# Decoder layer with top-k sparse attention, gated convolution and feed-forward blocks

A Trainium2 kernel in Tile, and a series of changes to it. Each change is traced through the code, then its result is given.

The kernel runs a decoder layer as a list of steps: index scores, attention and convolution projections, gates, branch products, the output projection and the feed-forward part. Weight chunks are loaded into four `wr` tiles and split into high and low F32R tiles of tags `wh` and `wl` by `advance`, which keeps at most `WHL = 4` such chunks with a use still to come. Attention runs in slices (`att_step`) laid over the gate steps and a few beside them, and a generator of top-k rounds on VectorE is drawn on after each step from `side_from` on. Later gates go through `gate_pair`, which forms two gates from shared block products held in PSUM tiles across several steps. Most activations share 28 slots of tag `k4`, PSUM tiles share 8 of tag `ps`, and Tile's tracked dependencies order the engines.

## The inputs

The reference program's inputs, by name, type and shape:

~~~text
x: float32 [1, 512, 1024]
p: float32 [1, 1, 512, 256]
ln_emb_g: float32 [1024]
ln_emb_b: float32 [1024]
w_in: float32 [1, 1024, 4808]
b_gate: float32 [1, 2, 1024]
kv_norm_g: float32 [1, 128]
w_uk: float32 [1, 8, 128, 64]
w_uv: float32 [1, 8, 128, 64]
k_idx_ln_g: float32 [1, 64]
k_idx_ln_b: float32 [1, 64]
mix_conv_w: float32 [1, 3, 512]
mix_conv_b: float32 [1, 512]
w_br_att: float32 [1, 512, 1024]
w_br_conv: float32 [1, 512, 1024]
w_o: float32 [1, 1024, 1024]
ln1_g: float32 [1, 1024]
ln1_b: float32 [1, 1024]
w_ffn_up: float32 [1, 1024, 5632]
ffn_conv_w: float32 [1, 3, 5632]
ffn_conv_b: float32 [1, 5632]
w_ffn_down: float32 [1, 2816, 1024]
w_ple_gate: float32 [1, 1024, 1024]
b_ple_gate: float32 [1, 1024]
w_ple: float32 [1, 256, 1024]
ln2_g: float32 [1, 1024]
ln2_b: float32 [1, 1024]
~~~

## The kernel

This version passes the check below. Parts that the changes do not touch are left out, as marked.

~~~python
from contextlib import ExitStack
import concourse.bass as bass
import concourse.tile as tile
from concourse import mybir
from concourse._compat import with_exitstack
from concourse.masks import make_identity
F32 = mybir.dt.float32
F32R = mybir.dt.float32r
AF = mybir.ActivationFunctionType
OP = mybir.AluOpType
P = 128
S = 512
D = 1024
NB = S // P
KC = D // P
H = 8
R = 128
DFF = 2816
NF = DFF // P
PLE = 256
EPS = 1e-5
ALPHA = 2.0 ** 0.25
TOPK = 128
SCALE = 64 ** -0.5
WSCALE = 8 ** -0.5
NONCAUSAL = -3.0e38
PICKED = -3.4e38
LIMIT = -3.3e38
DROP = -1.0e30
NV_GATE, NV_MW, NV_MB, NV_FW, NV_FB, NV_EG, NV_EB = 0, 16, 28, 32, 164, 208, 216
NV = 224
class Chunk:
# ... lines 33 to 40 left out
    def dma(self):
        if self.tile_of is not None:
            return
        self.raw = self.k.wpool.tile([P, 1024], F32, name=f"wr{self.n}", tag="wr", bufs=self.k.RAW)
        self.k.nc.sync.dma_start(self.raw[:, self.cols], self.src[:, self.cols])
    def split(self):
# ... lines 47 to 61 left out
        else:
            self.hi = k.wpool.tile([P, 1024], F32R, name=f"wh{self.n}", tag="wh", bufs=k.WHL)
            self.lo = k.wpool.tile([P, 1024], F32R, name=f"wl{self.n}", tag="wl", bufs=k.WHL)
# ... lines 65 to 71 left out
class Kern:
    RAW = 4
    WHL = 4
    LEAD = 3
    NK4 = 28
    SIDE_NS = 3600
    ATT_AT = (-2, 0, 3, 5, 7, 9, 12, 14)
    def __init__(self, ctx, tc, a, out):
        self.ctx, self.tc, self.nc, self.a, self.out = ctx, tc, tc.nc, a, out
        self._n = 0
        self.wpool = ctx.enter_context(tc.tile_pool(name="wpool", bufs=1))
        self.main = ctx.enter_context(tc.tile_pool(name="main", bufs=1))
        self.small = ctx.enter_context(tc.tile_pool(name="small", bufs=1))
        self.psum = ctx.enter_context(tc.tile_pool(name="psum", bufs=1, space=bass.MemoryType.PSUM))
        self.dram = ctx.enter_context(tc.tile_pool(name="dram", bufs=1, space=bass.MemoryType.DRAM))
# ... lines 87 to 90 left out
    def k4(self, name, dt=F32, shape=(P, 1024)):
        return self.main.tile(list(shape), dt, name=name, tag="k4", bufs=self.NK4)
    def new_hT(self, name):
        self.hTt = [self.main.tile([P, 4, 2, S], F32R, name=f"{name}{i}", tag="hT", bufs=2) for i in range(2)]
# ... lines 95 to 110 left out
    def k2(self, name, dt=F32, shape=(P, 512)):
        return self.main.tile(list(shape), dt, name=name, tag="k2", bufs=8)
    def ps(self, name):
        return self.psum.tile([P, 512], F32, name=f"{name}_{self.counter()}", tag="ps", bufs=8)
    def sm(self, name, shape, dt=F32, bufs=1):
        return self.small.tile(list(shape), dt, name=f"{name}_{self.counter()}", tag=name, bufs=bufs)
# ... lines 117 to 179 left out
    def setup(self):
# ... lines 181 to 194 left out
        embedding(1)
        for i in range(2):
            nc.sync.dma_start(self.wx_raw[i], wv[:, 4 * i:4 * i + 4])
        nc.sync.dma_start(self.xb[2], a["x"][2 * P:3 * P, :])
        self.wple2 = self.k4("wple2", F32, (P, 2, 512))
        nc.sync.dma_start(self.wple2, a["w_b"][9].rearrange("p (k n) -> p k n", k=2))
        nc.sync.dma_start(self.xb[3], a["x"][3 * P:4 * P, :])
        self.neghalf = self.sm("neghalf", [P, 1])
        nc.vector.memset(self.neghalf, -0.5)
        self.drop = self.sm("drop", [P, 1])
        nc.vector.memset(self.drop, DROP)
        self.ident = self.sm("ident", [P, P])
        make_identity(nc, self.ident)
        self.kvg = self.sm("kvg", [P, R])
        self.kig = self.sm("kig", [P, 64])
        self.kib = self.sm("kib", [P, 64])
        self.tri = self.k4("tri", F32, (P, S))
        nc.gpsimd.memset(self.tri, 0.0)
        nc.gpsimd.affine_select(self.tri[:, 384:], self.tri[:, 384:], pattern=[[-1, P]],
                                compare_op=OP.is_ge, fill=NONCAUSAL, base=0, channel_multiplier=1)
        self.madd = {0: self.sm("madd0", [P, P])}
        nc.gpsimd.memset(self.madd[0], 0.0)
        nc.gpsimd.affine_select(self.madd[0], self.madd[0], pattern=[[-1, P]],
                                compare_op=OP.is_ge, fill=DROP, base=0, channel_multiplier=1)
        for b in range(1, NB):
            self.madd[b] = self.sm(f"madd{b}", [P, (b + 1) * P])
    def start(self):
        nc, a = self.nc, self.a
        self.new_hT("hT")
        self.hdram = [self.dram.tile([P, D], F32, name=f"hsp{b}", tag=f"hsp{b}") for b in range(NB)]
        self.pwdram = [self.dram.tile([P, D], F32, name=f"psp{i}", tag=f"psp{i}") for i in range(3)]
# ... lines 226 to 229 left out
        def stats(b, halves=(0, 1)):
            if 0 in halves:
                rn[b] = self.sm("st", [P, 2, 6], bufs=4), self.sm("mv", [P, 2], bufs=4)
            self.ln_stats(self.xb[b], rn[b][0], halves)
        def aggr(b):
            st, mv = rn[b]
            nc.vector.bn_aggr(mv, st)
            rn[b] = mv, self.rstd(mv[:, 1:2])
        def norm(b):
            x, (mv, r) = self.xb[b], rn[b]
            nc.vector.tensor_scalar(x, x, mv[:, 0:1], r, op0=OP.subtract, op1=OP.mult)
        def norm_by_scalar(b):
            mv, r, nmr = self.ln_aggr(rn[b][0])
            nc.scalar.activation(self.xb[b], self.xb[b], AF.Identity, bias=nmr, scale=r)
        def behind(b):
            nc.gpsimd.tensor_tensor(self.sm("behind", [P, 1], bufs=2), self.xb[b][:, :1], self.neghalf, op=OP.mult)
        xT = {}
        def turn(b):
            g = b // 2
            if b % 2 == 0:
                xT[g] = [self.ps("xT") for _ in range(4)]
            for c in range(KC):
                at = c % 2 * 256 + b % 2 * P
                nc.tensor.transpose(xT[g][c // 2][:, at:at + P], self.xb[b][:, c * P:(c + 1) * P], self.ident)
# ... lines 254 to 270 left out
        emb = {}
        def ple(b, c, half=0):
            if c == 0:
                emb[half, b] = self.ps("ple")
            nc.tensor.matmul(emb[half, b], self.pT[:, c, b * P:(b + 1) * P], (self.wple, self.wple2)[half][:, c],
                             start=c == 0, stop=c == 1, skip_group_check=True)
# ... lines 277 to 282 left out
        def wx_split(i, eng):
            raw = self.wx_raw[i // 2][:, i % 2 * 2:i % 2 * 2 + 2]
            nc.scalar.copy(wx[i][:, :, 0], raw)
            eng.tensor_tensor(wx[i][:, :, 1], raw, wx[i][:, :, 0].bitcast(F32), op=OP.subtract)
# ... lines 287 to 343 left out
            nc.tensor.transpose(self.ki_ps[:, tb], kn[:, :2].rearrange("p a d -> p (a d)"), self.ident)
        warm(16)
        for b in range(4):
            ple(b, 0)
        ple(0, 1)
        stats(0)
        norm_by_scalar(0)
        stats(1)
        turn(0)
        ple(1, 1)
        aggr(1)
        norm(1)
        turn(1)
        behind(1)
        for i in range(4):
            wx_split(i, nc.gpsimd)
        ple(2, 1)
        ple(3, 1)
        affine(0, 0)
        high(0, 0)
        ple_out(0)
        affine(0, 1)
        stats(2)
        aggr(2)
# ... lines 368 to 374 left out
        def ahead_of_lows():
            ple(0, 1, 1)
            turn(2)
            ple(1, 1, 1)
            ple_out(0, 1)
        stats(3)
# ... lines 381 to 429 left out
    def plan(self):
# ... lines 431 to 436 left out
        def chunk(src, **kw):
            c = Chunk(self, src, **kw)
            self.chunks.append(c)
            return c
        def step(fn, ws=()):
            i = len(self.steps)
            for w in ws:
                if w.need is None:
                    w.need = i
                w.last = i
            self.steps.append(fn)
# ... lines 448 to 450 left out
        LATE = slice(P, S)
        def qidx(j, w):
            def f():
                o = self.fm(w, LATE, "qi")
                t = self.k4(f"qi{j}", F32R, (P, 2, S - P))
                self.evac_split(t[:, 0], t[:, 1], o)
                self.qiT.append(t)
            return f
        def qatt(j, w):
            def f():
                o = self.fm(w, nm="qa")
                t = self.k4(f"qa{j}", F32R, (P, 2, S))
                self.evac_split_by_pool(f"qac{j}", t[:, 0], t[:, 1], o)
                self.qaT.append(t)
            return f
        self.first_half = []
        def in_halves(fn, w):
            ab = [slice(0, 256), slice(256, S)]
            def first():
                w.acc = self.ps("half")
                self.fm(w, ab[0], o=w.acc[:, ab[0]])
            def second():
                self.fm(w, ab[1], o=w.acc[:, ab[1]])
                fn(w.acc)
# ... lines 475 to 477 left out
        def scores(b, heads):
            SB = (b + 1) * P
            if b not in self.score:
                self.score[b] = self.k4(f"score{b}", F32, (P, SB))
            sc = self.score[b]
            os = self.pair_blocks("raw", [(self.qiT[h // 2], self.kiT) for h in heads[::2]],
                                  slice((b - 1) * P, b * P), SB)
            for h, o in zip(heads, os):
                rl = self.k2(f"rl{b}_{h}")[:, :SB]
                nc.scalar.activation(rl, o, AF.Relu, scale=SCALE)
                prev = self.tri[:, S - SB:] if h == 0 else sc
                nc.vector.scalar_tensor_tensor(sc, rl, self.widx[b][:, h:h + 1], prev,
                                               op0=OP.mult, op1=OP.add)
        def topk(b):
            SB = (b + 1) * P
            cur = self.score[b]
            tmp = [self.k2(f"tk{b}_{i}")[:, :SB] for i in range(2)]
            for r in range(TOPK // 8):
                m8 = self.sm("m8", [P, 8], bufs=2)
                nc.vector.max(m8, cur)
                nxt = tmp[r % 2]
                nc.vector.match_replace(nxt, m8, cur, PICKED)
                cur = nxt
                yield 2.084 * SB + 395
            nc.vector.scalar_tensor_tensor(self.madd[b], cur, LIMIT, self.drop.to_broadcast([P, SB]),
                                           op0=OP.is_ge, op1=OP.mult)
            self.ready.add(b)
            yield SB
        def topks():
            for b in range(1, NB):
                yield from topk(b)
        self.ready = {0}
        self.side = topks()
        self.side_from = None
        self.kT = []
        self.latent_w = {}
        def latent_prep(name):
            def f():
                raw = self.k2(f"{name}_raw")
                nc.scalar.dma_start(raw, a[name])
                w = self.latent_w[name] = self.k4(name, F32R, (P, 2, 512))
                nc.scalar.copy(w[:, 0], raw)
                nc.gpsimd.tensor_tensor(w[:, 1], raw, w[:, 0].bitcast(F32), op=OP.subtract)
            return f
        def kproj():
# ... lines 523 to 542 left out
        def att_a(gs, b):
            SB = (b + 1) * P
            n = 4 * len(gs)
            mx, sums, nmx, rs = (self.sm(x, [P, 8], bufs=2)[:, :n] for x in ("mx", "sums", "nmx", "rs"))
            ls = []
            for g in gs:
                if b == 0:
                    t = self.k2(f"p{g}_{b}", F32, (P, 4, SB))
                    ls += [t[:, i] for i in range(4)]
                elif b == 1:
                    t = self.k4(f"p{g}_{b}", F32, (P, 4, SB))
                    ls += [t[:, i] for i in range(4)]
                else:
                    t = [self.k4(f"p{g}_{b}_{i}", F32, (P, 2, S)) for i in range(2)]
                    ls += [t[i // 2][:, i % 2, :SB] for i in range(4)]
            os = self.pair_blocks("lg", [(self.qaT[2 * g + i], self.kT[2 * g + i]) for g in gs for i in range(2)],
                                  slice(b * P, (b + 1) * P), SB)
            for i, l in enumerate(ls):
                nc.vector.tensor_tensor_reduce(l, os[i], self.madd[b], 1.0, -3.0e38, OP.add, OP.max,
                                               mx[:, i:i + 1])
            nc.vector.tensor_scalar(nmx, mx, -SCALE, None, op0=OP.mult)
            for i, l in enumerate(ls):
                nc.scalar.activation(l, l, AF.Exp, bias=nmx[:, i:i + 1], scale=SCALE,
                                     accum_out=sums[:, i:i + 1])
            nc.vector.reciprocal(rs, sums)
            for i, l in enumerate(ls):
                nc.vector.tensor_scalar(l, l, rs[:, i:i + 1], None, op0=OP.mult)
            return ls
        def att_b(g, b, ls):
            pv = self.pv.setdefault(g, {})
            for c in range(b + 1):
                t = self.ps("pT")
                for i in range(4):
                    nc.tensor.transpose(t[:, i * P:(i + 1) * P], ls[i][:, c * P:(c + 1) * P], self.ident)
                if c == b and b % 2:
                    pv[c, b // 2] = self.k2(f"pT{g}_{b}_{c}", F32, (P, 4, P))
                elif (c, b // 2) not in pv:
                    pv[c, b // 2] = self.k4(f"pT{g}_{b}_{c}", F32, (P, 4, 2 * P))
                at = slice(0, P) if c == b else slice(b % 2 * P, b % 2 * P + P)
                nc.scalar.copy(pv[c, b // 2][:, :, at], t.rearrange("p (h t) -> p h t", h=4))
        def att_c(g):
            for j in range(2 * g, 2 * g + 2):
                o = self.ps("at")
                for half in range(2):
                    for c in range(2 * half + 2):
                        for i in range(2):
# ... lines 589 to 591 left out
                            nc.tensor.matmul(o[64 * i:64 * i + 64, 256 * half + 256 - n:256 * half + 256],
                                             self.vals[c][:, 64 * h:64 * h + 64], x,
                                             start=c == 0, stop=c == 2 * half + 1, skip_group_check=True)
                t = self.k4(f"at{j}", F32R, (P, 2, S))
                self.evac_split(t[:, 0], t[:, 1], o)
                self.attT.append(t)
            del self.pv[g]
        self.att_state, self.pv = {}, {}
        seq = [((0, 1), 0), ((0, 1), 1), ((0,), 2), ((0,), 3), ((1,), 2), ((1,), 3)]
        def att_step(n):
            def f():
                if n in (5, 7):
                    att_c(n // 7)
                if 0 <= n - 1 < len(seq):
                    gs, b = seq[n - 1]
                    ls = self.att_state.pop(n - 1)
                    for i, g in enumerate(gs):
                        att_b(g, b, ls[4 * i:4 * i + 4])
                if 0 <= n < len(seq):
                    gs, b = seq[n]
                    while b not in self.ready:
                        next(self.side)
                    self.att_state[n] = att_a(gs, b)
            return f
        self.cvT = []
        self.cv = {}
        def conv_sb(dst, src, wcol, bcol, tap):
            v = self.vec
            nc.scalar.activation(dst, src, AF.Identity, bias=v[:, bcol:bcol + 1], scale=v[:, wcol + 2 * tap:wcol + 2 * tap + 1])
            nc.vector.scalar_tensor_tensor(dst[:, 1:], src[:, :S - 1], v[:, wcol + tap:wcol + tap + 1], dst[:, 1:],
                                           op0=OP.mult, op1=OP.add)
            nc.vector.scalar_tensor_tensor(dst[:, 2:], src[:, :S - 2], v[:, wcol:wcol + 1], dst[:, 2:],
                                           op0=OP.mult, op1=OP.add)
        def conv_mix(dst, src, j):
            v = self.vec
            w = [v[:, NV_MW + j + 4 * i:NV_MW + j + 4 * i + 1] for i in range(3)]
            nc.scalar.activation(dst, src, AF.Identity, bias=v[:, NV_MB + j:NV_MB + j + 1], scale=w[2])
            for i in (1, 0):
                t = self.k2(f"tap{i}{j}")
                n = S - 2 + i
                nc.scalar.mul(t[:, :n], src[:, :n], w[i])
                nc.gpsimd.tensor_tensor(dst[:, 2 - i:], dst[:, 2 - i:], t[:, :n], op=OP.add)
        def cvc(o, j):
            t = self.k2(f"cvc{j}")
            nc.scalar.copy(t, o)
            self.cv["c"] = t
        def cvx(o, j):
# ... lines 639 to 652 left out
            def f():
                fns[kind](self.fm(w, nm="cv"), j)
# ... lines 655 to 658 left out
        def first_flip():
            for b in ((0, 1), (1, 0)):
                nc.scalar.mul(self.hblock[b], self.hblock[b], -1.0)
        def first_sum(n):
            b11, b12, b21, b22 = (self.hblock[g, h] for g in range(2) for h in range(2))
            to, what = ((b11, b12), (b12, b22), (b22, b11), (b21, b22))[n]
            nc.gpsimd.dma_start(to, what, accum_op=OP.add, max_dma_last_dim=4096)
        def first_parts(n):
            def f():
                b = self.hblock[((0, 0), (0, 1), (1, 1), (1, 0))[n]]
                hi, lo = (self.k4(f"fs{x}{n}", F32R, (P, 4, 256)) for x in "hl")
                nc.scalar.copy(hi, b)
                self.low("p", lo, b, hi)
                self.hsum[n] = [(hi[:, c], lo[:, c]) for c in range(4)]
            return f
        def block_rows(g, h):
            return [tuple(self.hT[4 * g + c][:, k, 256 * h:256 * h + 256] for k in range(2)) for c in range(4)]
        def block_mm(o, w, at, rows, start, stop):
            wh, wl = (t.rearrange("p (k m) -> p k m", k=KC)[:, 4 * at:4 * at + 4] for t in (w.hi, w.lo))
            for c, (xh, xl) in enumerate(rows):
                for i, (l, r) in enumerate(((wh, xh), (wh, xl), (wl, xh))):
                    nc.tensor.matmul(o, l[:, c], r, start=start and c + i == 0, stop=stop and c == 3 and i == 2,
                                     skip_group_check=True)
        def pair_chunks(i):
            def sums():
                t, g, u = self.k4(f"ps{i}"), first.raw, up.raw
                v = nc.vector
                g0, g1, u0, u1 = g[:, :512], g[:, 512:], u[:, :512], u[:, 512:]
# ... lines 687 to 689 left out
                v.tensor_tensor(g0, g0, u0, op=OP.add)
                return t
            up = wa(i + 1, resident="raw")
            first = wa(i)
            second = chunk(None, tile_of=sums)
            third = first.held = chunk(None, tile_of=lambda: first.raw)
            fourth = up.held = chunk(None, tile_of=lambda: up.raw[:, 512:], cols=512)
            return up, first, second, third, fourth
        self.gblocks = {}
        def gate_pair(j, n, w):
            A, B = slice(0, 256), slice(256, 512)
            bias = [self.vec[:, NV_GATE + 8 * i + j:NV_GATE + 8 * i + j + 1] for i in range(2)]
            def f():
                if n == 0:
                    t = self.k4(f"sig{j}", F32, (P, 2, S))
                    self.gs[j] = [t[:, 0], t[:, 1]]
                    self.gblocks[j] = [self.ps("gtb")[:, :256] for _ in range(3)]
                x, y, z = self.gblocks[j]
                ga, gc = self.gs[j]
                if n == 0:
                    block_mm(x, w, 0, block_rows(0, 0), True, False)
                    nc.scalar.copy(ga[:, A], x)
                    block_mm(y, w, 1, block_rows(1, 0), True, True)
                    nc.vector.tensor_tensor(ga[:, A], ga[:, A], y, op=OP.add)
                elif n == 1:
                    block_mm(z, w, 0, self.hsum[0], True, False)
                    nc.scalar.mul(gc[:, B], z, -1.0)
                    block_mm(x, w, 1, self.hsum[2], False, False)
                    nc.scalar.copy(ga[:, B], x)
                elif n == 2:
                    block_mm(z, w, 1, block_rows(1, 1), False, True)
                    nc.vector.tensor_tensor(ga[:, B], ga[:, B], z, op=OP.add)
                    block_mm(x, w, 0, self.hsum[1], False, False)
                    nc.vector.tensor_tensor(gc[:, B], gc[:, B], x, op=OP.subtract)
                    nc.scalar.activation(ga, ga, AF.Sigmoid, bias=bias[0])
                else:
                    block_mm(x, w, 0, self.hsum[3], False, True)
                    nc.scalar.activation(gc[:, A], x, AF.Sigmoid, bias=bias[1], scale=-1.0)
                    nc.scalar.activation(gc[:, B], gc[:, B], AF.Sigmoid, bias=bias[1])
                    del self.gblocks[j]
            return f
        def gate(j, which, w):
            def f():
                o = self.fm(w, nm="gt")
                if which == 0:
                    self.gs[j] = [None, o]
                    return
                pa, pc = self.gs[j][1], o
                if j < 2:
                    s = [self.k2(f"sig{j}{i}") for i in range(2)]
                else:
                    t = self.k4(f"sig{j}", F32, (P, 2, S))
                    s = [t[:, 0], t[:, 1]]
                for i, src in ((0, pa), (1, pc)):
                    col = NV_GATE + 8 * i + j
                    nc.scalar.activation(s[i], src, AF.Sigmoid, bias=self.vec[:, col:col + 1])
                self.gs[j] = s
# ... lines 747 to 749 left out
            def f():
                wh, wl = (t.rearrange("p (j k m) -> p j k m", j=2, k=4) for t in (w.hi, w.lo))
                for i in range(2):
                    j = 2 * jj + i
                    s = self.gs[j]
                    o = self.ps("br")
                    for c in range(4):
                        self.mm3(o, wh[:, i, c], wl[:, i, c], src[c][:, 0], src[c][:, 1], c == 0, c == 3)
                    nc.vector.tensor_tensor(s[which], o, s[which], op=OP.mult)
                    if which == 0:
                        nc.vector.tensor_tensor(s[0], s[0], s[1], op=OP.add)
                        d = self.k4(f"mT{j}", F32R, (P, 2, S))
                        nc.scalar.copy(d[:, 0], s[0])
                        nc.gpsimd.tensor_tensor(d[:, 1], s[0], d[:, 0].bitcast(F32), op=OP.subtract)
                        self.mT.append(d)
                        del self.gs[j]
            return f
        def tok_mm(o, w, kk, act, b, start, stop, n=slice(0, 512), check=True):
# ... lines 768 to 770 left out
            nc.tensor.matmul(o, act[:, 0, tb], wl, start=False, stop=False, skip_group_check=not check)
            nc.tensor.matmul(o, act[:, 1, tb], wh, start=False, stop=stop, skip_group_check=not check)
        def wb(i, **kw):
            return chunk(a["w_b"][i], **kw)
        def and_scores(j, fn):
            def f():
                fn()
                if j < 0:
                    self.small_keys()
                    return
                if j == 3:
                    self.between()
                for b in (3, 2, 1):
                    scores(b, range(2 * j, 2 * j + 2))
            return f
        early = [(wa(8 + i, lo="vp"[i], resident=True), kind) for i, kind in enumerate("cx")]
        for w, kind in early:
            w.second = in_halves(lambda o, kind=kind: fns[kind](o, 0), w)
        for j in range(4):
            fn = qidx(j, w := wa(j))
            step(and_scores(j - 2, fn) if j else fn, [w])
        for i, (w, kind) in enumerate(early):
            step(and_scores(2 + i, w.second), [w])
            w.need = 0
        def with_att(n, fn):
            i = len(self.steps)
            self.own_advance.add(i)
            def f():
                att_step(n)()
                self.advance(i)
                fn()
            return f
        def and_latent(fn, proj):
            def f():
                fn()
                proj()
            return f
        at_first = len(self.steps)
        order = [("b", 0)] + [("q", j) for j in range(4)] + [(kind, j) for j in range(1, 4) for kind in "cxb"]
        front = len(order)
        att_at = {front + (at if at < 10 else 2 * at - 10): n for n, at in enumerate(self.ATT_AT)}
        order += [("g", 0, 0), ("g", 0, 1), ("g", 1, 0), ("g", 1, 1), ("r", 0, 1),
                  ("g", 2, 0), ("g", 2, 1), ("g", 3, 0), ("g", 3, 1), ("r", 1, 1)]
        order += [("G", j, n) for j in range(4, 8) for n in (0, 3, 1, 2)] + [("G", 8, 3)]
        order += [("r", 2, 1), ("r", 0, 0), ("r", 1, 0), ("r", 2, 0), ("r", 3, 1), ("r", 3, 0)]
        at_slot, pairs = [], {}
        for i, o in enumerate(order):
            if i >= front and (o[0] != "G" or o[2] in (0, 1)):
                at_slot.append(len(self.steps))
            if o[0] == "g":
                w = wa(20 + 2 * o[1] + o[2], lo="p" if i < 16 else "v")
                fn = gate(o[1], o[2], w)
            elif o[0] == "G":
                j, k = o[1] - (o[2] == 3), o[2]
                if j not in pairs:
                    if j < 4:
                        continue
                    pairs[j] = pair_chunks(20 + 2 * j)
                w = pairs[j][1 + k]
                fn = gate_pair(j, k, w)
            elif o[0] == "r":
                w = chunk(a["w_br"][2 * o[1] + o[2]], lo="p" if i < 16 else "v")
                fn = branch(o[1], o[2], w)
            elif o[0] == "q":
                w = wa(4 + o[1], lo="v" if o[1] == 1 else "p")
                fn = qatt(o[1], w)
            else:
                w = wa(8 + 3 * o[1] + "cxb".index(o[0]), lo="p" if i else "v")
                fn = conv(*o, w)
            if i in (8, 10):
                fn = and_latent(fn, kproj if i == 8 else vproj)
            n = att_at.get(i)
            if n is not None:
                fn = with_att(n, fn)
            step(fn, [w] if o[0] != "G" or k else pairs[j][:2])
        for n in range(4):
            self.preps.setdefault(at_first + (9, 11, 12, 13)[n], []).append(first_parts(n))
        self.side_from = at_first - 1
        self.preps.setdefault(2, []).append(first_flip)
        for n in range(4):
            self.preps.setdefault((3, 5, 6, 7)[n], []).append(lambda n=n: first_sum(n))
        self.h1 = []
        self.res = {}
        def res_load(to, name):
            self.res[to] = self.k4(to)
            self.bcast(name, D, self.res[to], nc.sync)
        self.res_load = res_load
        def res_scale(to):
            nc.scalar.mul(self.res[to], self.res[to], ALPHA)
        def res_gain(b):
            nc.vector.tensor_tensor(self.xb[b], self.xb[b], self.res["ge"], op=OP.mult)
        def res_spill(b):
            nc.sync.dma_start(self.hdram[b], self.xb[b])
        def res_shift(b):
            nc.gpsimd.dma_start(self.hdram[b], self.res["be"], accum_op=OP.add, max_dma_last_dim=4096)
        def res_rows():
            self.hr = []
            for b in range(NB):
                t = self.k4(f"hr{b}")
                nc.sync.dma_start(t, self.hdram[b])
                self.hr.append(t)
        def ln1_load():
            self.g1, self.b1 = self.k4("g1"), self.k4("b1")
            self.bcast("ln1_g", D, self.g1)
            self.bcast("ln1_b", D, self.b1)
        def last_rows():
            res_gain(2)
            res_gain(3)
        self.between = last_rows
        for at, f, *v in ((1, res_scale, "ge"), (2, res_gain, 0), (2, res_gain, 1), (3, res_spill, 0), (3, res_spill, 1),
                          (1, res_load, "be", "ln_emb_b"), (4, res_scale, "be"), (5, res_shift, 0), (5, res_shift, 1),
                          (at_first, res_spill, 2), (at_first, res_spill, 3),
                          (at_first + 1, res_shift, 2), (at_first + 1, res_shift, 3), (at_slot[17], res_rows)):
            self.preps.setdefault(at, []).append(lambda f=f, v=v: f(*v))
        self.zps = {}
        def onto(h, b):
            self.zps[h, b] = self.ps("wo")
            nc.scalar.copy(self.zps[h, b], self.hr[b][:, 512 * h:512 * h + 512])
        self.preps.setdefault(len(self.steps) - 1, []).append(lambda: [onto(0, b) for b in range(NB)])
        def wo_half0(kk, w):
            def f():
                if kk == 0:
                    ln1_load()
                for i in range(2):
                    for b in range(NB):
                        tok_mm(self.zps[0, b], w, i, self.mT[2 * kk + i], b, False, kk == 3 and i == 1, check=False)
                if kk == 2:
                    onto(1, 0)
                if kk == 3:
                    self.st1 = {}
                    for b in range(NB):
                        self.st1[b] = self.sm("st", [P, 2, 6], bufs=4)
                        nc.vector.bn_stats(self.st1[b][:, 0], self.zps[0, b])
# ... lines 904 to 918 left out
            def f():
                if b < NB - 1:
                    onto(1, b + 1)
                o = self.zps[1, b]
                for kk in range(4):
                    for i in range(2):
                        tok_mm(o, ws[kk], i, self.mT[2 * kk + i], b, False, kk == 3 and i == 1, check=False)
                nc.vector.bn_stats(self.st1[b][:, 1], o)
                ln1(b)
                if b >= 1:
                    ln1_T(b - 1)
# ... lines 930 to 937 left out
            def f():
                self.pw = [[self.k4(f"pw{h}{i}", F32, (P, 2, 512)) for i in range(2)] for h in range(2)]
                act = [[t.rearrange("p (k t) -> p k t", k=2)[:, k] for t in (pc.hi, pc.lo)] for k in range(2)]
                for b in range(2, NB):
                    tb = slice(b * P, (b + 1) * P)
                    o = self.ps("ple")
                    for k in range(2):
                        wh, wl = (t.rearrange("p (k n) -> p k n", k=2)[:, k] for t in (w.hi, w.lo))
                        self.mm3(o, act[k][0][:, tb], act[k][1][:, tb], wh, wl, k == 0, k == 1)
                    nc.scalar.copy(self.pw[1][b // 2][:, b % 2], o)
# ... lines 948 to 951 left out
            def f():
                gate_raw[u] = [self.k4(f"pgr{u}{i}") for i in range(4)]
                for i, t in enumerate(gate_raw[u]):
                    nc.sync.dma_start(t, a["w_b"][10 + 2 * i + u])
# ... lines 956 to 973 left out
        GATE = {"a": ("X", 0, 0), "b": ("Y", 1, 0), "cd": ("Z", None, 0), "acd": ("X", None, 2),
# ... lines 975 to 1023 left out
            def f():
                if name == "a" and u == 0:
                    self.bpg = self.k4("bpg")
                    self.bcast("b_ple_gate", D, self.bpg)
                gate_mm(name, u, w)
                if name == "a" and u == 0:
                    ln1_T(3)
                    self.row_sums(0)()
                if u == 1:
                    gate_done(name)
# ... lines 1034 to 1047 left out
        HALF = NF // 2
# ... lines 1049 to 1051 left out
        def slot(tiles, i, name, dt=F32):
            if i % 4 == 0:
                tiles.append(self.k4(f"{name}{i // 4}", dt, (P, 4, 256)))
            return tiles[i // 4][:, i % 4]
        def conv_up(j, which, o):
# ... lines 1057 to 1062 left out
            else:
                self.later.append(lambda: parts(j, self.ff.pop(j), t))
        def do_later():
            now, self.later = self.later, []
            for f in now:
                f()
        def parts(j, g, t):
            i, late = j % HALF, j >= HALF
            p = {n: slot(self.part[n], i, n) for n in (("B21", "B22") if late else ("T1", "T3"))}
            if late:
                p["T3"] = self.part["T3"][i // 4][:, i % 4]
            first, second = (p["B21"], p["B22"]) if late else (t[:, :256], p["T3"])
            v = nc.vector
            v.tensor_tensor(first, g[:, :256], t[:, :256], op=OP.mult)
            v.tensor_tensor(second, g[:, 256:], t[:, 256:], op=OP.mult)
            self.later.append(lambda: sums(i, late, p, first, second))
        def sums(i, late, p, first, second):
            v = nc.vector
            if late:
                v.tensor_tensor(p["T3"], second, p["T3"], op=OP.subtract)
            else:
                hi, lo = (slot(x, i, n, F32R) for x, n in zip(self.split["B11"], ("B11h", "B11l")))
                nc.scalar.copy(hi, first)
                nc.gpsimd.tensor_tensor(p["T1"], second, first, op=OP.subtract)
                v.tensor_tensor(lo, first, hi.bitcast(F32), op=OP.subtract)
        def last_sums(q):
            n = 4 if q < 2 else HALF - 8
            t1, b22, b21 = (self.part[x][q][:, :n] for x in ("T1", "B22", "B21"))
            t2, t4 = (self.k4(f"{x}{q}", F32, (P, 4, 256)) for x in ("T2", "T4"))
            nc.vector.tensor_tensor(t2[:, :n], t1, b22, op=OP.subtract)
            nc.vector.tensor_tensor(t4[:, :n], t2[:, :n], b21, op=OP.add)
            self.part["T2"].append(t2)
            self.part["T4"].append(t4)
        def ffn(j, which, w):
            def f():
                o = self.fm(w, nm="ff")
                do_later()
                conv_up(j, which, o)
            return f
        self.later = []
        BY_BLOCKS = list(range(1, 20))
        EARLY = 15
        wsum = {j: [self.dram.tile([P, 1024], F32, name=f"ws{i}{j}", tag=f"ws{i}{j}") for i in range(2)]
# ... lines 1106 to 1108 left out
            def f():
                if i == 0:
                    nc.sync.dma_start(wsum[j][0][:, :512], u[:, :512])
                    nc.sync.dma_start(wsum[j][0][:, 512:], g[:, :512])
                else:
                    nc.sync.dma_start(wsum[j][1][:, :512], g[:, 512:])
                    nc.sync.dma_start(wsum[j][1][:, 512:], g[:, :512])
# ... lines 1116 to 1122 left out
            def f():
                b11, b12, b21, b22 = (self.hblock[g, h] for g in range(2) for h in range(2))
                t, x, y, minus = ((b11, b11, b12, False), (b12, b22, b12, False),
                                  (b11, b11, b22, True), (b21, b11, b21, True))[n]
                if minus:
                    nc.vector.scalar_tensor_tensor(t, x, -1.0, y, op0=OP.mult, op1=OP.subtract)
                else:
                    nc.vector.tensor_tensor(t, x, y, op=OP.subtract)
            return f
        def row_parts(n):
            def f():
                b = self.hblock[((0, 0), (0, 1), (0, 0), (1, 0))[n]]
                hi, lo = (self.k4(f"hs{x}{n}", F32R, (P, 4, 256)) for x in "hl")
                nc.scalar.copy(hi, b)
                nc.vector.tensor_tensor(lo, b, hi.bitcast(F32), op=OP.subtract)
                self.hsum[n] = [(hi[:, c], lo[:, c]) for c in range(4)]
            return f
        self.blocks = {}
        def by_blocks(j, n, w):
            def f():
# ... lines 1143 to 1145 left out
                A, B = slice(0, 256), slice(256, 512)
# ... lines 1147 to 1170 left out
        NCH = 6
        wd = a["w_dn"]
        sd = {n: [self.dram.tile([P, 1024], F32, name=f"sd{n}{i}", tag=f"sd{n}{i}") for i in range(NCH)]
# ... lines 1174 to 1218 left out
        for q in range(3):
            self.preps.setdefault(at_ff + n_ff - (4, 2, 0)[q], []).append(lambda q=q: last_sums(q))
        def at_step(at, f, eng=None):
            def g():
                if eng is not None:
# ... lines 1224 to 1250 left out
        TAILC = 4
        PRODUCTS = ((wd[0], "B11", "X"), (wd[1], "B21", "Y"), (sd["acd"], "T2", "X"), (wd[3], "T4", "W"),
# ... lines 1253 to 1255 left out
        def take_part(name, q):
            n = 4 if q < 2 else HALF - 8
            if name in ("B21", "T1"):
                if q == 0:
                    t = [self.main.tile([P, 4, 2, S], F32R, name=f"{name}{x}", tag="hT", bufs=2) for x in "hl"]
# ... lines 1261 to 1332 left out
            def f():
                if n == 0 and kk == 0:
                    load_last()
                bank = PRODUCTS[n][2]
                if kk == 0 and n not in (2, 4):
                    self.banks[bank] = [[self.ps("dn")[:, :c[1] - c[0]] for c in cuts(n, blk)] for blk in range(2)]
                for blk in range(2):
                    for o, c in zip(self.banks[bank][blk], cuts(n, blk)[:1]):
                        product_mm(o, slice(*c), n, kk, w, blk)
                if kk == NCH - 1 and n < 5:
                    after_product(n)
                if n == 5 and kk in (1, 3):
                    last_norm(kk // 2)
                if n == 6:
                    finish_late(kk)
# ... lines 1348 to 1352 left out
        def last_norm(b):
# ... lines 1354 to 1364 left out
            qs = [(F1, gb[1])] + ([] if by_pool else [(F0, gb[0])])
            def first():
                for q, (g, _) in qs:
                    c = slice(q.start, 256 if b == NB - 1 and q is F0 else q.stop)
# ... lines 1369 to 1385 left out
            def f():
                for at, (o, c) in enumerate(zip(self.banks["V"][blk], cuts(6, blk))):
                    for kk in range(0 if at else NCH - TAILC, NCH):
                        product_mm(o, slice(*c), 6, kk, ws[kk], blk)
                    if at:
                        nc.vector.bn_stats(self.st2[b][:, at], o)
                    else:
                        add_to(b, slice(*c), o)
                        part_stats(b, slice(*c))
                    if self.pending:
                        self.pending.pop()()
                last_norm(b)
# ... lines 1398 to 1416 left out
        for c in reversed(self.chunks):
            c.due = max(min(c.need - c.lead, nxt - 1 if c.last > c.need else nxt), c.after)
            nxt = c.due
    def advance(self, i, most=10 ** 9):
        ch = self.chunks
        def load():
            while self.nd < len(ch):
                live = [x for x in ch[:self.nd] if x.tile_of is None]
                at = next((n for n, x in enumerate(live) if (x.held or x).at >= self.ns), len(live))
                if ch[self.nd].tile_of is None and len(live) - at >= self.RAW:
                    break
                ch[self.nd].dma()
                self.nd += 1
        load()
        while self.ns < min(len(ch), most) and ch[self.ns].due <= i:
            c = ch[self.ns]
            if not c.resident and sum(not x.resident and x.last >= i for x in ch[:self.ns]) >= self.WHL:
                break
            c.split()
            self.ns += 1
            load()
    def run(self):
        for i, fn in enumerate(self.steps):
            if i not in self.own_advance:
                self.advance(i)
            for f in self.preps.get(i, ()):
                f()
            fn()
            if self.side_from is not None and i >= self.side_from:
                left = self.SIDE_NS
                while left > 0:
                    c = next(self.side, None)
                    if c is None:
                        self.side_from = None
                        break
                    left -= c
@with_exitstack
def tile_decoder_layer(ctx: ExitStack, tc: tile.TileContext, a: dict, out: bass.AP):
    Kern(ctx, tc, a, out).build()
def _layout(inputs):
    import numpy as np
    g = {k: np.asarray(v) for k, v in inputs.items()}
    w_in = g["w_in"][0]
    at = np.cumsum([0, 512, 128, 512, 64, 8, 512, 512, 512, 1024, 1024])
    q_att, c_kv, q_idx, k_idx, w_idx, cv_b, cv_c, cv_x, g_att, g_conv = (
        w_in[:, at[i]:at[i + 1]] for i in range(10))
    def rows(w):
        return w.reshape(w.shape[0] // P, P, w.shape[1]).transpose(1, 0, 2)
# ... lines 1465 to 1509 left out
def kernel(**inputs):
# ... lines 1511 to 1516 left out
    for name, v in _layout(inputs).items():
        v = np.ascontiguousarray(v)
        arrays[f"in_{name}"] = v
        args[name] = nc.dram_tensor(f"in_{name}", v.shape, mybir.dt.from_np(v.dtype), kind="ExternalInput").ap()
    out = nc.dram_tensor("out", (S, D), F32, kind="ExternalOutput").ap()
# ... lines 1522 to 1526 left out
~~~

## The check

Each version is built for the chip and then run in the instruction-level simulator with its race detector on. The run must end, and the outputs must be finite and agree with the reference within bounds. A version can fail by a data race (a PSUM bank conflict among them), a semaphore race, a deadlock, NaN or inf, wrong values, a read of memory that it has not written, or a refusal by the build. The simulator fills memory that was never written with NaN and refuses most reads of bytes that still belong to an earlier tile. Tile gives a tile its slot at its first write; tiles of one tag take their slots in the order in which the code first writes them, while other ready work may be reordered; a deadlock over slots is found when the kernel is built.

## Change 1, to the kernel above

This one passes the check and is taken as given; some later changes start from it.

~~~diff
--- before.py
+++ after.py
@@ -808,11 +808,12 @@
         at_first = len(self.steps)
         order = [("b", 0)] + [("q", j) for j in range(4)] + [(kind, j) for j in range(1, 4) for kind in "cxb"]
         front = len(order)
-        att_at = {front + (at if at < 10 else 2 * at - 10): n for n, at in enumerate(self.ATT_AT)}
-        order += [("g", 0, 0), ("g", 0, 1), ("g", 1, 0), ("g", 1, 1), ("r", 0, 1),
-                  ("g", 2, 0), ("g", 2, 1), ("g", 3, 0), ("g", 3, 1), ("r", 1, 1)]
-        order += [("G", j, n) for j in range(4, 8) for n in (0, 3, 1, 2)] + [("G", 8, 3)]
-        order += [("r", 2, 1), ("r", 0, 0), ("r", 1, 0), ("r", 2, 0), ("r", 3, 1), ("r", 3, 0)]
+        order += [("g", 0, 0), ("g", 0, 1), ("g", 1, 0), ("g", 1, 1), ("r", 0, 1)]
+        order += [("G", j, n) for j in range(2, 5) for n in (0, 3, 1, 2)] + [("r", 1, 1)]
+        order += [("G", j, n) for j in range(5, 8) for n in (0, 3, 1, 2)] + [("r", 2, 1), ("G", 8, 3)]
+        order += [("r", 0, 0), ("r", 1, 0), ("r", 2, 0), ("r", 3, 1), ("r", 3, 0)]
+        slots = [i for i, o in enumerate(order) if i >= front and (o[0] != "G" or o[2] in (0, 1))]
+        att_at = {slots[at] if at >= 0 else front + at: n for n, at in enumerate(self.ATT_AT)}
         at_slot, pairs = [], {}
         for i, o in enumerate(order):
             if i >= front and (o[0] != "G" or o[2] in (0, 1)):
@@ -823,7 +824,7 @@
             elif o[0] == "G":
                 j, k = o[1] - (o[2] == 3), o[2]
                 if j not in pairs:
-                    if j < 4:
+                    if j < 2:
                         continue
                     pairs[j] = pair_chunks(20 + 2 * j)
                 w = pairs[j][1 + k]
~~~

## Change 2, on top of change 1

This one passes the check and is taken as given; some later changes start from it.

~~~diff
--- before.py
+++ after.py
@@ -201,8 +201,6 @@
         nc.sync.dma_start(self.xb[3], a["x"][3 * P:4 * P, :])
         self.neghalf = self.sm("neghalf", [P, 1])
         nc.vector.memset(self.neghalf, -0.5)
-        self.drop = self.sm("drop", [P, 1])
-        nc.vector.memset(self.drop, DROP)
         self.ident = self.sm("ident", [P, P])
         make_identity(nc, self.ident)
         self.kvg = self.sm("kvg", [P, R])
@@ -499,8 +497,7 @@
                 nc.vector.match_replace(nxt, m8, cur, PICKED)
                 cur = nxt
                 yield 2.084 * SB + 395
-            nc.vector.scalar_tensor_tensor(self.madd[b], cur, LIMIT, self.drop.to_broadcast([P, SB]),
-                                           op0=OP.is_ge, op1=OP.mult)
+            nc.vector.tensor_scalar(self.madd[b], cur, LIMIT, DROP, op0=OP.is_ge, op1=OP.mult)
             self.ready.add(b)
             yield SB
         def topks():
@@ -564,10 +561,11 @@
             for i, l in enumerate(ls):
                 nc.scalar.activation(l, l, AF.Exp, bias=nmx[:, i:i + 1], scale=SCALE,
                                      accum_out=sums[:, i:i + 1])
-            nc.vector.reciprocal(rs, sums)
-            for i, l in enumerate(ls):
-                nc.vector.tensor_scalar(l, l, rs[:, i:i + 1], None, op0=OP.mult)
-            return ls
+            def scale():
+                nc.vector.reciprocal(rs, sums)
+                for i, l in enumerate(ls):
+                    nc.vector.tensor_scalar(l, l, rs[:, i:i + 1], None, op0=OP.mult)
+            return ls, scale
         def att_b(g, b, ls):
             pv = self.pv.setdefault(g, {})
             for c in range(b + 1):
@@ -598,7 +596,7 @@
             del self.pv[g]
         self.att_state, self.pv = {}, {}
         seq = [((0, 1), 0), ((0, 1), 1), ((0,), 2), ((0,), 3), ((1,), 2), ((1,), 3)]
-        def att_step(n):
+        def att_step(n, late=False):
             def f():
                 if n in (5, 7):
                     att_c(n // 7)
@@ -611,7 +609,9 @@
                     gs, b = seq[n]
                     while b not in self.ready:
                         next(self.side)
-                    self.att_state[n] = att_a(gs, b)
+                    self.att_state[n], self.att_scale = att_a(gs, b)
+                    if not late:
+                        self.att_scale()
             return f
         self.cvT = []
         self.cv = {}
@@ -698,6 +698,7 @@
         self.gblocks = {}
         def gate_pair(j, n, w):
             A, B = slice(0, 256), slice(256, 512)
+            copy = nc.vector.tensor_copy if j < 5 else nc.scalar.copy
             bias = [self.vec[:, NV_GATE + 8 * i + j:NV_GATE + 8 * i + j + 1] for i in range(2)]
             def f():
                 if n == 0:
@@ -708,14 +709,17 @@
                 ga, gc = self.gs[j]
                 if n == 0:
                     block_mm(x, w, 0, block_rows(0, 0), True, False)
-                    nc.scalar.copy(ga[:, A], x)
+                    copy(ga[:, A], x)
                     block_mm(y, w, 1, block_rows(1, 0), True, True)
                     nc.vector.tensor_tensor(ga[:, A], ga[:, A], y, op=OP.add)
                 elif n == 1:
                     block_mm(z, w, 0, self.hsum[0], True, False)
-                    nc.scalar.mul(gc[:, B], z, -1.0)
+                    if j < 5:
+                        nc.vector.tensor_scalar(gc[:, B], z, -1.0, None, op0=OP.mult)
+                    else:
+                        nc.scalar.mul(gc[:, B], z, -1.0)
                     block_mm(x, w, 1, self.hsum[2], False, False)
-                    nc.scalar.copy(ga[:, B], x)
+                    copy(ga[:, B], x)
                 elif n == 2:
                     block_mm(z, w, 1, block_rows(1, 1), False, True)
                     nc.vector.tensor_tensor(ga[:, B], ga[:, B], z, op=OP.add)
@@ -792,13 +796,19 @@
         for i, (w, kind) in enumerate(early):
             step(and_scores(2 + i, w.second), [w])
             w.need = 0
-        def with_att(n, fn):
+        def with_att(n, fn, late):
             i = len(self.steps)
             self.own_advance.add(i)
-            def f():
-                att_step(n)()
-                self.advance(i)
+            late = late and n < len(seq)
+            def f():
+                if n == 0:
+                    self.advance(i)
+                att_step(n, late)()
+                if n:
+                    self.advance(i)
                 fn()
+                if late:
+                    self.att_scale()
             return f
         def and_latent(fn, proj):
             def f():
@@ -842,14 +852,14 @@
                 fn = and_latent(fn, kproj if i == 8 else vproj)
             n = att_at.get(i)
             if n is not None:
-                fn = with_att(n, fn)
+                fn = with_att(n, fn, o[0] == "G")
             step(fn, [w] if o[0] != "G" or k else pairs[j][:2])
         for n in range(4):
-            self.preps.setdefault(at_first + (9, 11, 12, 13)[n], []).append(first_parts(n))
-        self.side_from = at_first - 1
+            self.preps.setdefault(at_first + (9, 9, 10, 13)[n], []).append(first_parts(n))
+        self.side_from = at_first
         self.preps.setdefault(2, []).append(first_flip)
         for n in range(4):
-            self.preps.setdefault((3, 5, 6, 7)[n], []).append(lambda n=n: first_sum(n))
+            self.preps.setdefault((3, 3, 4, at_first)[n], []).append(lambda n=n: first_sum(n))
         self.h1 = []
         self.res = {}
         def res_load(to, name):
@@ -877,11 +887,13 @@
         def last_rows():
             res_gain(2)
             res_gain(3)
+            res_spill(2)
+            res_spill(3)
         self.between = last_rows
         for at, f, *v in ((1, res_scale, "ge"), (2, res_gain, 0), (2, res_gain, 1), (3, res_spill, 0), (3, res_spill, 1),
-                          (1, res_load, "be", "ln_emb_b"), (4, res_scale, "be"), (5, res_shift, 0), (5, res_shift, 1),
-                          (at_first, res_spill, 2), (at_first, res_spill, 3),
-                          (at_first + 1, res_shift, 2), (at_first + 1, res_shift, 3), (at_slot[17], res_rows)):
+                          (1, res_load, "be", "ln_emb_b"), (4, res_scale, "be"), (4, res_shift, 0), (4, res_shift, 1),
+                          (at_first + 6, res_shift, 2), (at_first + 6, res_shift, 3),
+                          (at_slot[17], res_rows)):
             self.preps.setdefault(at, []).append(lambda f=f, v=v: f(*v))
         self.zps = {}
         def onto(h, b):
~~~

## Change 3, on top of change 1

~~~diff
--- before.py
+++ after.py
@@ -809,9 +809,9 @@
         order = [("b", 0)] + [("q", j) for j in range(4)] + [(kind, j) for j in range(1, 4) for kind in "cxb"]
         front = len(order)
         order += [("g", 0, 0), ("g", 0, 1), ("g", 1, 0), ("g", 1, 1), ("r", 0, 1)]
-        order += [("G", j, n) for j in range(2, 5) for n in (0, 3, 1, 2)] + [("r", 1, 1)]
-        order += [("G", j, n) for j in range(5, 8) for n in (0, 3, 1, 2)] + [("r", 2, 1), ("G", 8, 3)]
-        order += [("r", 0, 0), ("r", 1, 0), ("r", 2, 0), ("r", 3, 1), ("r", 3, 0)]
+        order += [("G", j, n) for j in range(2, 4) for n in (0, 3, 1, 2)] + [("r", 1, 1)]
+        order += [("G", j, n) for j in range(4, 8) for n in (0, 3, 1, 2)] + [("G", 8, 3)]
+        order += [("r", 2, 1), ("r", 0, 0), ("r", 1, 0), ("r", 2, 0), ("r", 3, 1), ("r", 3, 0)]
         slots = [i for i, o in enumerate(order) if i >= front and (o[0] != "G" or o[2] in (0, 1))]
         att_at = {slots[at] if at >= 0 else front + at: n for n, at in enumerate(self.ATT_AT)}
         at_slot, pairs = [], {}
~~~

The change moves the step of branch(1, 1) ahead of pair 4's products and that of branch(2, 1) behind the last gate product. Two things are to be checked: whether both halves of self.gs[3][1] hold their sigmoid when branch(1, 1) multiplies them, and whether the wh and wl tiles are first written in an order that their four slots can serve.

`gate_pair(3, n, w)` writes `gc[:, B]` at n == 1 and 2, but `gc[:, A]` and the sigmoid of `gc[:, B]` only at n == 3. That step is listed as ("G", 4, 3), since n == 3 lowers j by one. In the new order ("r", 1, 1) follows ("G", 3, 2) directly, and ("G", 4, 0) and ("G", 4, 3) come behind it. Gate 2 is complete, through ("G", 3, 3). For j = 3, `branch` runs `nc.vector.tensor_tensor(s[which], o, s[which], op=OP.mult)` over all 512 columns of `sig3`'s second half. Columns 0 to 255 have never been written as `sig3`; those bytes still belong to the k4 tile that held the slot before, and the read is refused.

A second fault lies behind it: n == 3 would later overwrite the product in A and apply a sigmoid to the product in B. The read comes first.

The wh and wl place holds. Chunks stand as pair 3, branch(1, 1), pair 4, and `advance` splits in that order only while fewer than `WHL = 4` nonresident chunks have `x.last >= i`; the branch chunk gets its slot two steps before its use.

Verdict: it reads memory that it has not written, or goes out of bounds.

Result: the version read memory that it had not written, or went out of bounds.

~~~text
RuntimeError: Attempt to read data for sbuf tensor sig3_2545 (id: 435) accessed memory that's potentially conflicting with
  - p0_3_0_2309 (line 92, id: 400)
~~~

## Change 4, on top of change 2

~~~diff
--- before.py
+++ after.py
@@ -696,6 +696,7 @@
             fourth = up.held = chunk(None, tile_of=lambda: up.raw[:, 512:], cols=512)
             return up, first, second, third, fourth
         self.gblocks = {}
+        self.late_scale = None
         def gate_pair(j, n, w):
             A, B = slice(0, 256), slice(256, 512)
             copy = nc.vector.tensor_copy if j < 5 else nc.scalar.copy
@@ -720,6 +721,9 @@
                         nc.scalar.mul(gc[:, B], z, -1.0)
                     block_mm(x, w, 1, self.hsum[2], False, False)
                     copy(ga[:, B], x)
+                    if self.late_scale:
+                        self.late_scale()
+                        self.late_scale = None
                 elif n == 2:
                     block_mm(z, w, 1, block_rows(1, 1), False, True)
                     nc.vector.tensor_tensor(ga[:, B], ga[:, B], z, op=OP.add)
@@ -801,14 +805,15 @@
             self.own_advance.add(i)
             late = late and n < len(seq)
             def f():
-                if n == 0:
+                ahead = n == 0 or late
+                if ahead:
                     self.advance(i)
                 att_step(n, late)()
-                if n:
+                if not ahead:
                     self.advance(i)
                 fn()
                 if late:
-                    self.att_scale()
+                    self.late_scale = self.att_scale
             return f
         def and_latent(fn, proj):
             def f():
@@ -1096,7 +1101,7 @@
             else:
                 hi, lo = (slot(x, i, n, F32R) for x, n in zip(self.split["B11"], ("B11h", "B11l")))
                 nc.scalar.copy(hi, first)
-                nc.gpsimd.tensor_tensor(p["T1"], second, first, op=OP.subtract)
+                v.tensor_tensor(p["T1"], second, first, op=OP.subtract)
                 v.tensor_tensor(lo, first, hi.bitcast(F32), op=OP.subtract)
         def last_sums(q):
             n = 4 if q < 2 else HALF - 8
@@ -1457,6 +1462,8 @@
             fn()
             if self.side_from is not None and i >= self.side_from:
                 left = self.SIDE_NS
+                if i == self.side_from:
+                    left *= 2
                 while left > 0:
                     c = next(self.side, None)
                     if c is None:
~~~

The change runs advance before att_step in late steps, hands the scaling to gate_pair through self.late_scale, doubles the first side budget and computes T1 on VectorE. Two things are to be checked: whether the k4 tiles written by advance get slots without waiting on releases that att_step makes later, and whether self.late_scale runs on each ls before att_b reads it.

The k4 tile that a pair's weight chunks bring is `self.k4(f"ps{i}")`, made by `sums` for the second chunk. `late` holds for att_step(3), (4) and (5), on gate_pair(2, 0), (3, 0) and (4, 0): steps s, s+3 and s+7. The second chunks are needed at s+1, s+5 and s+9, so `LEAD = 3` makes them due at s-2, s+2 and s+6. At each, three nonresident chunks have `x.last >= i`, below `WHL = 4`, and they split there. The moved calls split pair 2's fourth chunk at s and the third chunks of pairs 3 and 4, each as the fourth live wh tile; at s pair 3's first chunk counts four and breaks. No k4 write passes ahead of att_step.

`self.late_scale` is set after the n == 0 products and called in n == 1, at s+1, s+5 and s+9. `att_b` reads those `ls` in att_step(4), (5) and (6), at s+3, s+7 and s+12; att_step(6) sets none, since n < len(seq) fails. The doubled budget runs topk rounds after the last scores, and T1's inputs lie in SBUF, where GpSimd read them.

Verdict: it passes the check.

Result: the version passed the check.

## Change 5, on top of change 2

~~~diff
--- before.py
+++ after.py
@@ -348,11 +348,11 @@
         norm_by_scalar(0)
         stats(1)
         turn(0)
-        ple(1, 1)
         aggr(1)
         norm(1)
         turn(1)
         behind(1)
+        ple(1, 1)
         for i in range(4):
             wx_split(i, nc.gpsimd)
         ple(2, 1)
@@ -696,6 +696,7 @@
             fourth = up.held = chunk(None, tile_of=lambda: up.raw[:, 512:], cols=512)
             return up, first, second, third, fourth
         self.gblocks = {}
+        self.late_scale = None
         def gate_pair(j, n, w):
             A, B = slice(0, 256), slice(256, 512)
             copy = nc.vector.tensor_copy if j < 5 else nc.scalar.copy
@@ -720,6 +721,9 @@
                         nc.scalar.mul(gc[:, B], z, -1.0)
                     block_mm(x, w, 1, self.hsum[2], False, False)
                     copy(ga[:, B], x)
+                    if self.late_scale:
+                        self.late_scale()
+                        self.late_scale = None
                 elif n == 2:
                     block_mm(z, w, 1, block_rows(1, 1), False, True)
                     nc.vector.tensor_tensor(ga[:, B], ga[:, B], z, op=OP.add)
@@ -801,14 +805,15 @@
             self.own_advance.add(i)
             late = late and n < len(seq)
             def f():
-                if n == 0:
+                ahead = n == 0 or late
+                if ahead:
                     self.advance(i)
                 att_step(n, late)()
-                if n:
+                if not ahead:
                     self.advance(i)
                 fn()
                 if late:
-                    self.att_scale()
+                    self.late_scale = self.att_scale
             return f
         def and_latent(fn, proj):
             def f():
@@ -1096,7 +1101,7 @@
             else:
                 hi, lo = (slot(x, i, n, F32R) for x, n in zip(self.split["B11"], ("B11h", "B11l")))
                 nc.scalar.copy(hi, first)
-                nc.gpsimd.tensor_tensor(p["T1"], second, first, op=OP.subtract)
+                v.tensor_tensor(p["T1"], second, first, op=OP.subtract)
                 v.tensor_tensor(lo, first, hi.bitcast(F32), op=OP.subtract)
         def last_sums(q):
             n = 4 if q < 2 else HALF - 8
@@ -1457,6 +1462,8 @@
             fn()
             if self.side_from is not None and i >= self.side_from:
                 left = self.SIDE_NS
+                if i == self.side_from:
+                    left *= 2
                 while left > 0:
                     c = next(self.side, None)
                     if c is None:
~~~

The change issues ple(1, 1) later, runs advance before late attention, scales through self.late_scale, doubles the first side budget and computes T1 on VectorE. Two things are to be checked: whether the tiles that advance now writes ahead of att_step get k4 slots without a circular wait, and whether self.late_scale scales each ls before its att_b.

Late steps are those of gate_pair(2, 0), (3, 0) and (4, 0), here s, s+3 and s+7, carrying att_step(3), (4) and (5). The moved `advance(i)` still counts `x.last >= i`, so step i's own chunk keeps its place. At s it counts pair 2's first, second and third chunks, splits the fourth, and breaks at pair 3's first with four. At s+3 and s+7 it splits only a third chunk, whose source is `first.raw`. The k4 tile `ps{i}` comes with second chunks, due at s-2, s+2 and s+6 by `LEAD = 3`, where three live chunks leave them room. Nothing of tag k4 is thus written ahead of att_step, and no circle over it can form.

The n == 1 products follow at s+1, s+5 and s+9 and call `self.late_scale`; `att_b` takes these `ls` at s+3, s+7 and s+12. Every `ls` is scaled once, before its transposes.

`ple(1, 1)` adds to `emb[0, 1]`, opened by `ple(1, 0)`, and takes no new PSUM tile; it still precedes `ple_out(0)`. The larger budget and T1 on VectorE keep every operand's writer ahead of it.

Verdict: it passes the check.

Result: the version passed the check.

## Change 6, on top of change 2

~~~diff
--- before.py
+++ after.py
@@ -348,11 +348,11 @@
         norm_by_scalar(0)
         stats(1)
         turn(0)
-        ple(1, 1)
         aggr(1)
         norm(1)
         turn(1)
         behind(1)
+        ple(1, 1)
         for i in range(4):
             wx_split(i, nc.gpsimd)
         ple(2, 1)
@@ -696,6 +696,7 @@
             fourth = up.held = chunk(None, tile_of=lambda: up.raw[:, 512:], cols=512)
             return up, first, second, third, fourth
         self.gblocks = {}
+        self.late_scale = None
         def gate_pair(j, n, w):
             A, B = slice(0, 256), slice(256, 512)
             copy = nc.vector.tensor_copy if j < 5 else nc.scalar.copy
@@ -720,6 +721,9 @@
                         nc.scalar.mul(gc[:, B], z, -1.0)
                     block_mm(x, w, 1, self.hsum[2], False, False)
                     copy(ga[:, B], x)
+                    if self.late_scale:
+                        self.late_scale()
+                        self.late_scale = None
                 elif n == 2:
                     block_mm(z, w, 1, block_rows(1, 1), False, True)
                     nc.vector.tensor_tensor(ga[:, B], ga[:, B], z, op=OP.add)
@@ -801,14 +805,15 @@
             self.own_advance.add(i)
             late = late and n < len(seq)
             def f():
-                if n == 0:
+                ahead = n == 0 or late
+                if ahead:
                     self.advance(i)
                 att_step(n, late)()
-                if n:
+                if not ahead:
                     self.advance(i)
                 fn()
                 if late:
-                    self.att_scale()
+                    self.late_scale = self.att_scale
             return f
         def and_latent(fn, proj):
             def f():
~~~

The change issues ple(1, 1) after behind(1), runs advance before attention in late steps, and defers the scaling to gate_pair's n == 1 product through self.late_scale. Two things are to be checked: whether k4 slots can be granted in the new order of first writes between advance and att_step, and whether each ls is scaled before att_b transposes it.

`sums` is where a pair's chunks take a k4 tile, `ps{i}`, and it belongs to the second chunk. Let s, s+3 and s+7 be the steps of gate_pair(2, 0), (3, 0) and (4, 0), the late ones. Second chunks are used in n == 1, at s+1, s+5 and s+9, and become due three steps earlier, at s-2, s+2 and s+6. The count of nonresident chunks with `x.last >= i` is three at each, so they are split there, outside the late steps. In the late steps `advance(i)` reaches pair 2's fourth chunk and then the third chunks of pairs 3 and 4, which write wh and wl as the fourth live tile. The order of k4 first writes around att_step is unaltered.

After att_step(3) at s, the next n == 1 product is at s+1, and att_step(4) with its `att_b` at s+3. For att_step(4) and (5) the pairs are s+5 before s+7 and s+9 before s+12. `late_scale` is cleared after each call, so no `ls` is scaled twice.

`ple(1, 1)` ends the group in its own tile `emb[0, 1]`, after `turn(1)` and ahead of `ple_out(0)`, and claims no slot.

Verdict: it passes the check.

Result: the version passed the check.

## Change 7, on top of change 2

~~~diff
--- before.py
+++ after.py
@@ -348,11 +348,11 @@
         norm_by_scalar(0)
         stats(1)
         turn(0)
-        ple(1, 1)
         aggr(1)
         norm(1)
         turn(1)
         behind(1)
+        ple(1, 1)
         for i in range(4):
             wx_split(i, nc.gpsimd)
         ple(2, 1)
@@ -696,6 +696,7 @@
             fourth = up.held = chunk(None, tile_of=lambda: up.raw[:, 512:], cols=512)
             return up, first, second, third, fourth
         self.gblocks = {}
+        self.late_scale = None
         def gate_pair(j, n, w):
             A, B = slice(0, 256), slice(256, 512)
             copy = nc.vector.tensor_copy if j < 5 else nc.scalar.copy
@@ -720,6 +721,9 @@
                         nc.scalar.mul(gc[:, B], z, -1.0)
                     block_mm(x, w, 1, self.hsum[2], False, False)
                     copy(ga[:, B], x)
+                    if self.late_scale:
+                        self.late_scale()
+                        self.late_scale = None
                 elif n == 2:
                     block_mm(z, w, 1, block_rows(1, 1), False, True)
                     nc.vector.tensor_tensor(ga[:, B], ga[:, B], z, op=OP.add)
@@ -801,14 +805,15 @@
             self.own_advance.add(i)
             late = late and n < len(seq)
             def f():
-                if n == 0:
-                    self.advance(i)
+                ahead = n == 0 or late
+                if ahead:
+                    self.advance(i + late)
                 att_step(n, late)()
-                if n:
+                if not ahead:
                     self.advance(i)
                 fn()
                 if late:
-                    self.att_scale()
+                    self.late_scale = self.att_scale
             return f
         def and_latent(fn, proj):
             def f():
@@ -1096,7 +1101,7 @@
             else:
                 hi, lo = (slot(x, i, n, F32R) for x, n in zip(self.split["B11"], ("B11h", "B11l")))
                 nc.scalar.copy(hi, first)
-                nc.gpsimd.tensor_tensor(p["T1"], second, first, op=OP.subtract)
+                v.tensor_tensor(p["T1"], second, first, op=OP.subtract)
                 v.tensor_tensor(lo, first, hi.bitcast(F32), op=OP.subtract)
         def last_sums(q):
             n = 4 if q < 2 else HALF - 8
@@ -1457,6 +1462,8 @@
             fn()
             if self.side_from is not None and i >= self.side_from:
                 left = self.SIDE_NS
+                if i == self.side_from:
+                    left *= 2
                 while left > 0:
                     c = next(self.side, None)
                     if c is None:
~~~

The change issues ple(1, 1) later, calls advance(i + late) before late attention, scales through self.late_scale, doubles the first side budget and computes T1 on VectorE. Two things are to be checked: whether wh and wl slots suffice when advance counts by x.last >= i + 1 before step i's products are issued, and whether k4 tiles written ahead of att_step get slots.

Let s be the step of gate_pair(2, 0), late, with att_step(3). Pair 2's first, second, third and fourth chunks have `last` s, s+1, s+2 and s+4; pair 3's first, needed at s+3, is due at s by `LEAD = 3`. `advance(s + 1)` runs before gate_pair(2, 0) is issued. Its test drops pair 2's first chunk, counts second, third and the fourth just split, three against `WHL = 4`, and splits pair 3's first: a fifth tile for four wh slots.

The earliest slot to come free is pair 2's first, last read by the products into `y` in gate_pair(2, 0). `y` needs a ps slot, and three pT of `att_b`, four lg of `att_a` and `x` hold all eight. pT is emptied by `nc.scalar.copy`, lg into p0_3 tiles whose k4 first write follows those of pT; all of this is issued behind the waiting split. The split waits for `y`, `y` for a bank, the bank for work behind the split: a deadlock.

The split waits for no k4 slot: `ps{i}` of pair 2 was due at s-2 and that of pair 3 is due at s+2, so this `advance` writes no k4 tile.

Verdict: it deadlocks.

Result: the version deadlocked.

~~~text
DeadlockException: Deadlock detected!
Tile wh42_2290 (needed by I-2292, InstTensorCopy from kernel.py::66) is waiting for a slot of tag 'wh' of pool 'wpool' (bufs=4); all of that tag's slots are held by wh37_2046, wh38_2177, wh39_2210, wh40_2282.
Tile gtb_475_2348 (needed by I-2363, InstMatmult from kernel.py::680) is waiting for a slot of tag 'ps' of pool 'psum' (bufs=8); all of that tag's slots are held by gtb_474_2347, lg_470_2321, lg_471_2322, lg_472_2329, lg_473_2330, pT_463_2294, pT_464_2301, pT_465_2308.
Tile wr51_2486 (needed by I-2487, InstDMACopy from kernel.py::45) is waiting for a slot of tag 'wr' of pool 'wpool' (bufs=4); all of that tag's slots are held by wr41_1964, wr42_1995, wr46_2286, wr47_2288.
If the tiles on a line above must be live at the same time, raise bufs= for their tag or give some of them another tag.
[cut]
~~~
